# A change to a kernel

A Trainium2 kernel in Tile. Each change is traced through the code before it is run; then its result is given, and at the end why.

## The inputs

From the reference program:

~~~python
D_MODEL = 1024
BATCH = 1
SEQ = 256
DEPTH = 2
N_HEADS_A = 8
HEAD_DIM_A = 64
D_A = N_HEADS_A * HEAD_DIM_A
ATTN_PATTERNS = ((128, 1), (512, 4), (2048, 16))
ATTN_BLOCK = 128
NUM_BUCKETS = 32
MAX_DISTANCE = 2048
N_HEADS_M = 4
HEAD_DIM_M = 128
D_M = N_HEADS_M * HEAD_DIM_M
CONV_K = 4
MLSTM_CHUNK = 128
P_IN = 3 * D_A + 2 * D_M
D_FF = 2816
N_EXPERTS = 8
TOP_K = 2
D_FF_E = 3584
N_DENSE = (DEPTH + 1) // 2
N_MOE = DEPTH // 2
ALPHA = (2.0 * DEPTH) ** 0.25
BETA = (8.0 * DEPTH) ** -0.25
LN_EPS = 1e-5
CONV_CH = D_MODEL // 4
CONV_WIDTH = 31
MOBA_HEADS = 4
MOBA_HEAD_DIM = D_MODEL // 16
MOBA_WIDTH = MOBA_HEADS * MOBA_HEAD_DIM
MOBA_BLOCK = 256
MOBA_TOPK = 3
MOBA_Q_CHUNK = 64
GLA_HEADS = 4
GLA_WIDTH = D_MODEL // 2
GLA_DV = GLA_WIDTH // GLA_HEADS
GLA_DK = GLA_DV // 2
GLA_GATE_RANK = 16
GLA_TAU = 16.0
GLA_CHUNK = 32
MIX_WIDTH = CONV_CH + MOBA_WIDTH + GLA_WIDTH
FFN_CONV_WIDTH = 3
NORM_EPS = 1e-6
NEG_INF = -1e30
COL_A = 2 * CONV_CH
COL_B = 3 * MOBA_WIDTH
def setup_inputs(seed=0):
    out = dict(first_inputs(seed))
    for name, value in second_inputs(seed + 1).items():
        if name != "x":
            out[name + "_2"] = value
    return out
def setup_inputs(seed=0):
    import zlib
    import numpy as np
    out = dict(_drawn_inputs(seed))
    spreads = {}
    factors = {'b_gate': 8.0,
     'conv_b': 2.947,
     'm_norm_g': 6.485,
     'router_b': 7.921,
     'conv_b_2': 2.705,
     'conv_ln_b_2': 6.216,
     'gla_gate_b_2': 2.734,
     'ffn_conv_b_2': 3.057}
    for name, (base, spread) in spreads.items():
        noise = np.random.default_rng([zlib.crc32(name.encode()), seed]).standard_normal(out[name].shape)
        drawn = base * np.exp(spread * noise) if base else spread * noise
        out[name] = __import__('jax').numpy.asarray(drawn.astype(out[name].dtype))
    for name, factor in factors.items():
        out[name] = (out[name] * factor).astype(out[name].dtype)
    return out
~~~

## The kernel

This version passes the check below. Parts that the changes do not touch are left out, as marked.

~~~python
import math
from contextlib import ExitStack, nullcontext
from itertools import islice
import numpy as np
import concourse.bass as bass
import concourse.tile as tile
from concourse import mybir
F32 = mybir.dt.float32
F32R = mybir.dt.float32r
I32 = mybir.dt.int32
U32 = mybir.dt.uint32
AF = mybir.ActivationFunctionType
OP = mybir.AluOpType
AX = mybir.AxisListType
P = 128
D = 1024
KD = D // P
T = 256
TB = T // P
DEPTH = 2
D_A = 512
H_A, HD_A = 8, 64
H_M, HD_M = 4, 128
N_BUCKETS, MAX_DIST = 32, 2048
PATTERNS = ((128, 1), (512, 4), (2048, 16))
D_FF = 2816
N_E, D_E = 8, 3584
SLOTS = 128
ALPHA = (2.0 * DEPTH) ** 0.25
LN_EPS = 1e-5
NORM_EPS = 1e-6
CONV_W = 31
CHUNK = 32
BIG = 1e30
WCOLS = 2048
FIRST_CUTS = [(0, 3), (3, 3), (6, 2)]
RAW, HL = 5, 3
SLOT = 3
LATER = 5
SHIFT = 8
OFFSETS = (40, 8, 16, 24)
SOON, FIRST, LAST = 70, 200, -200
class Pair:
    def __init__(self, hi, lo):
        self.parts = hi, lo
    def tokens(self, b, k):
        return tuple(t[:, b, k] for t in self.parts)
    def row(self, k):
        return tuple(t[:, :, k] for t in self.parts)
    def blocks(self, k0, n, b=slice(None)):
        return tuple(t[:, b, k0:k0 + n] for t in self.parts)
class Weights:
    def __init__(self, name, lead, r0, c0, shape):
        self.name, self.lead, self.r0, self.c0, self.shape = name, lead, r0, c0, shape
    def __getitem__(self, s):
        r, c = s if isinstance(s, tuple) else (s, slice(None))
        r0, r1, _ = r.indices(self.shape[0])
        c0, c1, _ = c.indices(self.shape[1])
        return Weights(self.name, self.lead, self.r0 + r0, self.c0 + c0, (r1 - r0, c1 - c0))
class Store:
    NAMES = ("w_in", "w_gate", "w_br_a", "w_br_m", "w_o", "ffn_w13", "ffn_w2", "exp_w13", "exp_w2",
             "w_in_2", "w_out_2", "ffn_w_up_2", "ffn_w_down_2")
    def __init__(self, nc, data):
        self.data, self.blocks, self.used = data, {}, 0
        self.size = sum(data[n].size for n in self.NAMES)
        self.ap = nc.dram_tensor("in_weights_dram", (self.size,), F32, kind="ExternalInput").ap()
    def matrix(self, name, *lead):
        return Weights(name, lead, 0, 0, self.data[name].shape[len(lead):])
    def block(self, w):
        key = w.name, w.lead, w.r0, w.c0, w.shape
        if key not in self.blocks:
            self.blocks[key] = self.used
            self.used += w.shape[0] * w.shape[1]
        n = w.shape[0] * w.shape[1] // P
        return bass.AP(tensor=self.ap.tensor, offset=self.ap.offset + self.blocks[key], ap=[[n, P], [1, n]])
    def array(self):
        out = np.empty(self.size, np.float32)
        for (name, lead, r0, c0, (r, c)), at in self.blocks.items():
            part = self.data[name][lead][r0:r0 + r, c0:c0 + c]
            out[at:at + r * c] = part.reshape(r // P, P, c).transpose(1, 0, 2).reshape(-1)
        assert self.used == self.size
        return out
class Net:
    def __init__(self, ctx, tc, a):
        self.tc, self.nc, self.a, self.ctx = tc, tc.nc, a, ctx
        nc = self.nc
        pool = lambda name, **k: ctx.enter_context(tc.tile_pool(name=name, **k))
# ... lines 88 to 92 left out
        self.pt = pool("tp", bufs=4, space=bass.MemoryType.PSUM)
        self.places, self.hold = [], []
        self.att = 3
        self.xs = self.xp.tile([P, 2, TB, KD, P], F32R, name="xs")
        self.xT = Pair(self.xs[:, 0], self.xs[:, 1])
        self.X = self.xp.tile([P, TB, D], F32, name="X")
        x = a["x"].rearrange("o (b p) d -> p (o b) d", p=P)
        self.ident = self.cp.tile([P, P], F32, name="ident")
        with tc.high_priority(1000):
            nc.sync.dma_start(self.ident, a["c_ident"])
            for b in range(TB):
# ... lines 104 to 106 left out
        self.nhalf = self.cp.tile([P, 8], F32, name="nhalf")
        nc.vector.memset(self.nhalf, -0.5)
        self.ones = self.cp.tile([P, P], F32, name="ones")
        nc.vector.memset(self.ones, 1.0)
    def mm(self):
        return self.pm.tile([P, 512], F32, name="mm")
    def tp(self):
        return self.pt.tile([P, 512], F32, name="tp")
    def split(self, hi, lo, src, after=None):
        act = self.nc.scalar.copy(hi, src)
        with self.tc.issue_after(after.ins) if after else nullcontext():
            dve = self.nc.vector.tensor_sub(lo, src, hi.bitcast(F32))
        self.last_split = act, dve
        return dve
    def behind(self):
        stack = ExitStack()
        for i in (*self.last_split, self.last_mm):
            stack.enter_context(self.tc.issue_after(i.ins))
        return stack
    def load(self, src, kb, n):
        place = self.places.pop(0) if self.places else None
        raw = place() if place else self.wp.tile([P, WCOLS], F32, name="raw", bufs=RAW)
        with self.tc.high_priority(SOON):
            self.last_load = self.nc.sync.dma_start(raw[:, :kb * n], self.a["weights"].block(src))
        return raw
    def weights(self, src, kb, n):
        raw = self.load(src, kb, n)
        with self.tc.high_priority(SOON):
            hi = self.wp.tile([P, WCOLS + SHIFT], F32R, name="whi")
            lo = self.wp.tile([P, WCOLS + SHIFT], F32R, name="wlo")
            self.split(hi[:, :kb * n], lo[:, :kb * n], raw[:, :kb * n], self.hold.pop(0) if self.hold else None)
        self.last_weights = self.last_split
        def part(k, s=slice(0, n)):
            return tuple(t[:, k * n + s.start:k * n + s.stop] for t in (hi, lo))
        return part
    def scratch(self):
        t = self.wp.tile([P, WCOLS], F32, name="scratch", tag="raw", bufs=RAW)
        return t.rearrange("p (b d) -> p b d", b=TB)
    def mul3(self, out, lhs, rhs, start, stop):
        mm = self.nc.tensor.matmul
        mm(out, lhs[0], rhs[0], start=start, stop=False)
        mm(out, lhs[0], rhs[1], start=False, stop=False)
        self.last_mm = mm(out, lhs[1], rhs[0], start=False, stop=stop)
    def gemm_t(self, w, xT, done, n=256):
        K, N = w.shape
        kb = K // P
        for c in range(0, N, n):
            part = self.weights(w[:, c:c + n], kb, n)
            for f in range(0, n // P, 2):
                bank = self.mm().rearrange("p (f t) -> p f t", t=T)
                for j in range(2):
                    s = slice((f + j) * P, (f + j + 1) * P)
                    for k in range(kb):
                        self.mul3(bank[:, j].rearrange("p (b t) -> p b t", b=TB), part(k, s), xT.row(k),
                                  k == 0, k == kb - 1)
                done(c // P + f, bank)
    def gemm(self, w, xT, kb=4, n=512, cuts=None, tail=2):
        K, N = w.shape
        nn = N // n
        ps = [[self.mm()[:, :n] for _ in range(nn)] for _ in range(TB)]
        cuts = cuts or [(k, kb) for k in range(0, K // P, kb)]
        groups = [[c] for c in cuts[:-tail]] + [cuts[-tail:]]
        first, last = cuts[0][0], sum(cuts[-1]) - 1
        for group in groups:
            work = []
            for k0, m in group:
                part = self.weights(w[k0 * P:(k0 + m) * P, :], m, N)
                work += [(k0 + k, k, part) for k in range(m)]
            for b in range(TB):
                todo = [(j, *w) for j in range(nn) for w in work] if group is groups[-1] else \
                    [(j, *w) for w in work for j in range(nn)]
                for j, kk, k, part in todo:
# ... lines 179 to 181 left out
    def gemm_pair(self, wa, wg, xT):
        ws = [self.weights(w, KD, 256) for w in (wa, wg)]
        banks = []
        for b in range(TB):
            bank = self.mm()
            for j, part in enumerate(ws):
                for k in range(KD):
                    self.mul3(bank[:, j * 256:(j + 1) * 256], xT.tokens(b, k), part(k), k == 0, k == KD - 1)
            banks.append(bank)
        return banks
    def act(self, *args, **kw):
        i = self.nc.scalar.activation(*args, **kw)
        self.last_act = i
        return i
    def new_pair(self, pool, name, n, tags=None):
        tags = tags or (name + "h", name + "l")
        return Pair(*(pool.tile([P, TB, n, P], F32R, name=name + c, tag=g) for c, g in zip("hl", tags)))
    def store(self, pair, k0, src):
        self.split(*pair.blocks(k0, src.shape[1]), src.rearrange("p k (b t) -> p b k t", b=TB))
    def transposed(self, xT, k0, b, src, n=4):
        bank = self.tp()
        for j in range(n):
            self.nc.tensor.transpose(bank[:, j * P:(j + 1) * P], src[:, j * P:(j + 1) * P], self.ident)
        self.split(*xT.blocks(k0, n, b), bank[:, :n * P].rearrange("p (j t) -> p j t", t=P))
    def rsqrt(self, out, var, eps, more=None):
        n = var.shape[1]
        v = self.sp.tile([P, 8], F32, name="rs_in")
        if more is None:
            self.nc.vector.tensor_scalar(v[:, :n], var, eps, None, op0=OP.add)
        else:
            self.nc.vector.tensor_scalar(v[:, :n], var, eps, more, op0=OP.add, op1=OP.add)
        self.last_pow = self.nc.gpsimd.tensor_tensor(out, v[:, :n], self.nhalf[:, :n], op=OP.pow)
    def row_bcast(self, pool, name, src, n, tag=None):
        t = pool.tile([P, n], F32, name=name, tag=tag or name)
        self.nc.gpsimd.dma_start(t, bass.AP(tensor=src.tensor, offset=src.offset, ap=[[0, P], [1, n]]))
        return t
    def rows_into(self, dst, src, queue=None):
        (queue or self.nc.gpsimd).dma_start(dst, bass.AP(tensor=src.tensor, offset=src.offset, ap=[[0, P], [1, dst.shape[1]]]))
    def columns(self, pool, name, rows):
        out, steps = self.column_steps(pool, name, rows)
        for load, turn in steps:
            turn(load())
        return out
    def column_steps(self, pool, name, rows):
        n = sum(r.shape[0] for r in rows)
        out = pool.tile([P, n], F32, name=name)
# ... lines 228 to 230 left out
        for c0 in range(0, n, P):
            part = flat[c0:c0 + P]
            m = len(part)
            def load(part=part, m=m):
                raw = self.sp.tile([P, P], F32, name="rows")
                i = 0
                while i < m:
                    r, r0 = part[i]
                    j = i
                    while j < m and part[j][0] is r:
                        j += 1
                    self.nc.gpsimd.dma_start(raw[i:j], r[r0:r0 + j - i])
                    i = j
                return raw
            def turn(raw, c0=c0, m=m):
                bank = self.tp()
                self.nc.tensor.transpose(bank[:, :m], raw[:m], self.ident[:m, :m])
                self.nc.vector.tensor_copy(out[:, c0:c0 + m], bank[:, :m])
            steps.append((load, turn))
        return out, steps
    def first_xT(self):
        xT = self.xT
        for b in range(TB):
            for k in range(0, KD, 4):
                self.transposed(xT, k, b, self.X[:, b, k * P:(k + 4) * P])
        return xT
    def moments(self, b, mv=None):
        nc, X = self.nc, self.X
        st = self.sp.tile([P, 2, 6], F32, name="ln_st")
        for j in range(2):
            nc.vector.bn_stats(st[:, j], X[:, b, j * 512:(j + 1) * 512])
        if mv is None:
            mv = self.sp.tile([P, 2], F32, name="ln_mv")
        nc.vector.bn_aggr(mv, st)
        return mv
    def layer_norm(self, G, B, b, xT=None, mv=None):
        nc, X = self.nc, self.X
        if mv is None:
            mv = self.moments(b)
        rs = self.sp.tile([P, 1], F32, name="ln_rs")
        self.rsqrt(rs, mv[:, 1:2], LN_EPS)
        for j in range(2):
            s = slice(j * 512, (j + 1) * 512)
            nc.vector.scalar_tensor_tensor(X[:, b, s], X[:, b, s], mv[:, 0:1], G[:, s], op0=OP.subtract, op1=OP.mult)
            nc.vector.scalar_tensor_tensor(X[:, b, s], X[:, b, s], rs, B[:, s], op0=OP.mult, op1=OP.add)
            if xT is not None:
                self.transposed(xT, 4 * j, b, X[:, b, s])
    def rms(self, G, b, out, xT=None, store=None):
        nc, X = self.nc, self.X
        ss = self.sp.tile([P, 2], F32, name="rms_ss")
        for j in range(2):
            s = slice(j * 512, (j + 1) * 512)
            nc.scalar.activation(out[:, s], X[:, b, s], AF.Square, scale=1.0 / math.sqrt(D), accum_out=ss[:, j:j + 1])
        rs = self.sp.tile([P, 1], F32, name="rms_rs")
        self.rsqrt(rs, ss[:, 0:1], NORM_EPS, ss[:, 1:2])
        for j in range(2):
            s = slice(j * 512, (j + 1) * 512)
            nc.vector.scalar_tensor_tensor(out[:, s], X[:, b, s], rs, G[:, s], op0=OP.mult, op1=OP.mult)
            if xT is not None:
                self.transposed(xT, 4 * j, b, out[:, s])
            if store is not None:
                nc.sync.dma_start(store[:, s], out[:, s])
    def residual(self, ps, b, alpha):
        for j in range(2):
            s = slice(j * 512, (j + 1) * 512)
            if alpha == 1.0:
                self.nc.vector.tensor_add(self.X[:, b, s], self.X[:, b, s], ps[b][j])
            else:
                self.nc.vector.scalar_tensor_tensor(self.X[:, b, s], self.X[:, b, s], alpha, ps[b][j],
                                                    op0=OP.mult, op1=OP.add)
    def bias_rows(self, pool):
        nc, a = self.nc, self.a
        rb = pool.tile([N_BUCKETS + 1, H_A], F32, name="rb")
        nc.vector.memset(rb, 1.0)
        nc.gpsimd.dma_start(rb[:N_BUCKETS], a["rel_bias"])
        hot = pool.tile([N_BUCKETS + 1, 384], F32, name="hot", tag="att_p", bufs=self.att)
        nc.gpsimd.dma_start(hot, a["c_bucket"])
        J = pool.tile([P, P], F32, name="J", tag="att_pT", bufs=self.att)
        nc.gpsimd.dma_start(J, a["c_flip"])
        def rest():
            bank = self.tp()
            nc.tensor.matmul(bank[:H_A, :384], rb, hot, start=True, stop=True)
            row = pool.tile([H_A, 384], F32, name="row", tag="att_p", bufs=self.att)
            nc.vector.tensor_scalar(row, bank[:H_A, :384], -1.0, None, op0=OP.mult)
            dr = self.dram.tile([H_A, 384], F32, name="rowd")
            nc.gpsimd.dma_start(dr, row)
            hank = [pool.tile([P, 4, T], F32, name="hank", tag=g) for g in ("yah", "yal")]
            for i, t in enumerate(hank):
                nc.gpsimd.dma_start(t, bass.AP(tensor=dr.tensor, offset=dr.offset + i * 4 * 384,
                                               ap=[[1, P], [384, 4], [1, T]]))
            return J, hank
        return rest
    def bias_table(self, J, hank):
        nc = self.nc
        for h in range(0, H_A, 2):
            bank = self.tp()
            nc.tensor.matmul(bank, J, hank[h // 4][:, h % 4:h % 4 + 2].rearrange("p h k -> p (h k)"), start=True, stop=True)
            nc.scalar.copy(self.Tb[:, h:h + 2].rearrange("p h k -> p (h k)"), bank)
    def softmax_pair(self, pool, qT, kT, blk, biases):
        nc = self.nc
        S = [self.tp() for _ in range(2)]
# ... lines 332 to 336 left out
        for i in range(2):
            p = pool.tile([P, 384], F32, name="att_p", bufs=self.att)
            nc.vector.tensor_add(p[:, 0:128], S[i][:, 0:128], biases[i][:, 128:256])
            nc.vector.tensor_add(p[:, 128:384], S[i][:, 128:384], biases[i])
            mn = pool.tile([P, 2], F32, name="att_mn", bufs=4)
# ... lines 342 to 345 left out
    def exp_head(self, p, mn, den):
        nc = self.nc
        nc.scalar.activation(p[:, 0:128], p[:, 0:128], AF.Exp, bias=mn[:, 0:1], scale=-1.0, accum_out=den[:, 0:1])
        self.last_exp = nc.scalar.activation(p[:, 128:384], p[:, 128:384], AF.Exp, bias=mn[:, 1:2], scale=-1.0,
                                             accum_out=den[:, 1:2])
    def transpose_p(self, pool, p):
        nc = self.nc
        bank = self.tp()
        for j in range(3):
            nc.tensor.transpose(bank[:, j * P:(j + 1) * P], p[:, j * P:(j + 1) * P], self.ident)
        pT = pool.tile([P, 3, P], F32, name="att_pT", bufs=self.att)
        nc.scalar.copy(pT.rearrange("p j q -> p (j q)"), bank[:, :384])
        return pT
    def dilated(self, pool, qT, kT, v, yT):
        nc = self.nc
        Y = None
        for blk in range(H_A // 2):
            heads = self.softmax_pair(pool, qT, kT, blk, [self.Tb[:, 2 * blk + i] for i in range(2)])
            pTs = []
            for p, mn in heads:
                den = pool.tile([P, 2], F32, name="att_den", bufs=4)
# ... lines 367 to 372 left out
            if blk % 2 == 0:
                Y = self.tp().rearrange("p (b t) -> p b t", t=T)
# ... lines 375 to 381 left out
    def mlstm_conv(self, pool, prm, xm):
        nc = self.nc
        cw = lambda j, h: prm[:, 16 + j * 4 + h:17 + j * 4 + h]
        xc = pool.tile([P, H_M, T], F32, name="t4a")
# ... lines 386 to 391 left out
        sg = pool.tile([P, H_M * T], F32, name="sg", tag="t4b")
# ... lines 393 to 397 left out
    def mlstm(self, pool, par, xm, xc, zg):
# ... lines 399 to 401 left out
        A, B = self.rank2
        qk = pool.tile([P, 2, H_M, T], F32, name="mqk")
        vT = pool.tile([P, H_M, T], F32, name="vT", tag="t4b")
# ... lines 405 to 412 left out
        v1 = pool.tile([P, TB, H_M, HD_M + 1], F32, name="v1")
# ... lines 414 to 423 left out
        kt = pool.tile([P, H_M, P], F32, name="kw")
# ... lines 425 to 429 left out
        R = pool.tile([4, 4, T], F32, name="rows4")
# ... lines 431 to 441 left out
        m1 = pool.tile([4, 1], F32, name="m1")
# ... lines 443 to 448 left out
        iw = pool.tile([4, P], F32, name="iw")
# ... lines 450 to 453 left out
        emn = pool.tile([P, TB, 4], F32, name="emn")
        nc.vector.tensor_copy(emn.rearrange("p b h -> p (b h)"), ep[:, :8])
        Dx = pool.tile([P, TB, H_M, P], F32, name="t4c")
# ... lines 457 to 466 left out
        qs = pool.tile([P, H_M, P], F32, name="qs")
# ... lines 468 to 470 left out
        C = pool.tile([P, H_M, HD_M + 1], F32, name="Cst")
# ... lines 472 to 476 left out
        st = pool.tile([P, TB, H_M, P], F32, name="t4a")
# ... lines 478 to 484 left out
        ym = pool.tile([P, TB, H_M, HD_M], F32, name="ym", tag="t4c")
        yT = self.new_pair(pool, "ym", 4, ("xm", "t4b"))
        for b in range(TB):
            banks = []
            den = pool.tile([P, H_M], F32, name="m_den", bufs=2)
            mv = pool.tile([P, H_M, 2], F32, name="m_mv", bufs=2)
            for h in range(0, H_M, 2):
# ... lines 492 to 499 left out
                for j in range(2):
                    s6 = pool.tile([P, 6], F32, name="m_s6", bufs=4)
# ... lines 502 to 505 left out
            var = pool.tile([P, H_M], F32, name="m_var", bufs=2)
            nc.vector.tensor_mul(var, mv[:, :, 1], den)
            nc.vector.tensor_mul(var, var, den)
            rs = pool.tile([P, H_M], F32, name="m_rs", bufs=2)
# ... lines 510 to 518 left out
    def mixer_params(self, l):
        nc, a, pool = self.nc, self.a, self.b1p
        rows = lambda t: t.rearrange("(r c) -> r c", c=P)
        prm, ((load, turn),) = self.column_steps(pool, "prm", [rows(a["b_gate"][l]),
                                                               a["conv_w"][l].rearrange("j (b c) -> (j b) c", c=P),
                                                               rows(a["conv_b"][l])])
        par = {"prm": prm}
        raw = load()
        wm = par["wm"] = pool.tile([P, 3, H_M, P], F32, name="wm")
# ... lines 528 to 530 left out
        w8 = pool.tile([P, 12, 8], F32, name="wif8")
        nc.gpsimd.dma_start(w8, a["w_if"][l].rearrange("(b p) e -> p b e", p=P))
        wif = par["wif"] = pool.tile([P, 12, 36], F32, name="wif")
        nc.vector.memset(wif, 0.0)
        bif = par["bif"] = pool.tile([36, 1], F32, name="bif")
        for i in range(2):
            nc.gpsimd.dma_start(bif[32 * i:32 * i + 4], a["b_if"][l, 4 * i:4 * i + 4].rearrange("(h o) -> h o", o=1))
        def gates():
            for i in range(2):
                nc.vector.tensor_copy(wif[:, :, 32 * i:32 * i + 4], w8[:, :, 4 * i:4 * i + 4])
        return par, lambda: turn(raw), gates
    def mixer(self, l, xT, par):
        nc, a, tc = self.nc, self.a, self.tc
        w_in = a["weights"].matrix("w_in", l)
        with tc.tile_pool(name=f"mix{l}", bufs=1) as pool:
            zg = pool.tile([P, TB, D_A], F32, name="zg")
# ... lines 547 to 551 left out
            xm = pool.tile([P, H_M, 3 + T], F32, name="xm")
# ... lines 553 to 568 left out
            qT = pool.tile([P, 4, T], F32, name="a_q")
            kT = pool.tile([P, 4, T], F32, name="a_k")
            v = pool.tile([P, TB, D_A], F32, name="a_v", tag="rows4")
# ... lines 572 to 582 left out
            gate_m = pool.tile([P, 8, T], F32, name="gate_m", tag="mqk")
            gates = [pool.tile([P, 4, T], F32, name="gate_a", tag=g) for g in ("t4a", "v1")]
            gates += [gate_m[:, 0:4], gate_m[:, 4:8]]
            def gate_out(f, bank):
                for j in range(2):
                    nc.scalar.activation(gates[f // 4][:, f % 4 + j], bank[:, j], AF.Identity,
                                         bias=prm[:, f + j:f + j + 1])
            self.gemm_t(a["weights"].matrix("w_gate", l), xT, gate_out)
            G = self.row_bcast(pool, "G", a["ln_g"][l, 0], D, tag="a_q")
            B = self.row_bcast(pool, "B", a["ln_b"][l, 0], D, tag="a_k")
# ... lines 593 to 596 left out
            def branch(i):
                def out(f, bank):
                    g = gates[2 * i + f // 4][:, f % 4:f % 4 + 2]
                    nc.vector.tensor_mul(g, g, bank)
                    if i:
                        g0 = gates[f // 4][:, f % 4:f % 4 + 2]
                        nc.vector.tensor_add(g0, g0, g)
                        self.store(mT, f, g0)
                return out
# ... lines 606 to 614 left out
    def ffn(self, xT):
# ... lines 616 to 618 left out
        with tc.tile_pool(name="ffn", bufs=1) as pool:
            hT = self.new_pair(pool, "h", nb)
            for f in range(0, nb, 2):
                s = pool.tile([P, 2, T], F32, name="sil", bufs=2)
# ... lines 623 to 631 left out
                def out(_, bank):
                    nc.vector.tensor_mul(s, s, bank)
                    self.store(hT, f, s)
                self.gemm_t(wg, xT, out)
            G = self.row_bcast(pool, "G", a["ln_g"][0, 1], D)
            B = self.row_bcast(pool, "B", a["ln_b"][0, 1], D)
# ... lines 638 to 644 left out
    def router_params(self):
        nc, a = self.nc, self.a
        self.rw = self.cp.tile([P, KD, N_E], F32, name="rw8")
        nc.gpsimd.dma_start(self.rw, a["router_w"][0].rearrange("(k p) e -> p k e", p=P))
        self.rb8 = self.row_bcast(self.cp, "rb8", a["router_b"][0], N_E)
        self.strict = self.cp.tile([P, P], F32, name="strict")
        nc.gpsimd.dma_start(self.strict, a["c_strict"])
        self.iota = self.cp.tile([P, SLOTS], F32, name="iota")
        nc.gpsimd.dma_start(self.iota, a["c_iota"])
    def router(self, pool, xT):
        nc = self.nc
        rw2 = self.sp.tile([P, KD, 2, N_E], F32R, name="rw2", tag="rows")
        with self.tc.issue_after(self.last_weights[0].ins), self.tc.issue_after(self.last_weights[1].ins):
            self.split(rw2[:, :, 0], rw2[:, :, 1], self.rw)
        rb, strict, iota = self.rb8, self.strict, self.iota
        gate = pool.tile([P, TB, N_E], F32, name="r_gate")
        sel = pool.tile([P, TB, N_E], F32, name="r_sel")
        rank = pool.tile([P, TB, N_E], F32, name="r_rank")
        for b in range(TB):
# ... lines 664 to 670 left out
            lg = pool.tile([P, N_E], F32, name="r_lg", bufs=2)
            nc.vector.tensor_add(lg, both[:, 0], rb)
            nc.vector.tensor_add(lg, lg, both[:, 1])
            top = pool.tile([P, 8], F32, name="r_top", bufs=2)
            nc.vector.max(top, lg)
            ix = pool.tile([P, 8], U32, name="r_ix", bufs=2)
            nc.vector.max_index(ix, top, lg)
            fx = pool.tile([P, 8], F32, name="r_fx", bufs=2)
            nc.vector.tensor_copy(fx, ix)
            w = pool.tile([P, 2], F32, name="r_w", bufs=2)
            e = pool.tile([P, 1], F32, name="r_e", bufs=2)
# ... lines 682 to 686 left out
            s2 = pool.tile([P, 2, N_E], F32, name="r_s2", bufs=2)
# ... lines 688 to 699 left out
        top = pool.tile([1, 8], F32, name="r_cmax")
        cnt = pool.tile([1, 8], F32, name="r_cnt")
        nc.vector.tensor_copy(cnt, rp[0:1, 16:24])
        nc.vector.max(top, cnt)
        most = pool.tile([1, 8], I32, name="r_most")
        nc.vector.tensor_copy(most, top)
        return gate, sel, rank, iota, most
    def place(self, pool, pair, sel, rank, iota):
        nc = self.nc
        pl = pool.tile([P, TB, 2, SLOTS], F32R, name="place", bufs=1)
        for j in range(2):
            e = 2 * pair + j
            for b in range(TB):
                self.last_place = nc.vector.tensor_scalar(pl[:, b, j], iota, rank[:, b, e:e + 1], sel[:, b, e:e + 1],
                                                          op0=OP.is_equal, op1=OP.mult)
        return pl
    def place_t(self, pool, pl):
        nc = self.nc
        plT = pool.tile([SLOTS, 2, T], F32R, name="placeT", bufs=2)
        bank = self.tp()
        for j in range(2):
            for b in range(TB):
                o = (j * TB + b) * P
                nc.tensor.transpose(bank[:, o:o + P], pl[:, b, j].bitcast(F32), self.ident)
        nc.scalar.copy(plT.rearrange("p j t -> p (j t)"), bank)
        return plT
    def gather(self, pl, Xs, xg, ks):
        nc = self.nc
        for k in ks:
            for i in range(2):
                bank = self.tp()
                for kk in range(2):
                    f = slice((k + kk) * P, (k + kk + 1) * P)
                    for b in range(TB):
                        nc.tensor.matmul(bank[:, kk * 256:kk * 256 + 256], Xs[i][:, b, f],
                                         pl[:, b].rearrange("p j s -> p (j s)"), start=b == 0, stop=b == TB - 1)
                dst = xg[i][:, k:k + 2].rearrange("p k j s -> p (k j s)")
                if i:
                    nc.vector.tensor_copy(dst, bank)
                else:
                    nc.scalar.copy(dst, bank)
    def experts(self, pool, Xs, gate, sel, rank, iota, later=None, first=True):
        nc, a = self.nc, self.a
        pairs, nk, half = {}, D_E // P, [None]
        def prepare(pair, ks=range(0, KD, 2)):
            pl = self.place(pool, pair, sel, rank, iota)
            n, at = 2 * KD * SLOTS, OFFSETS[pair]
            xg = [pool.tile([P, n + max(OFFSETS) + 8], F32R, name=name)[:, at:at + n].rearrange(
                "p (k j s) -> p k j s", k=KD, j=2) for name in ("xgh", "xgl")]
            self.gather(pl, Xs, xg, ks)
            pairs[pair] = xg, pl, self.place_t(pool, pl) if len(ks) == KD // 2 else None
        def rest():
            xg, pl, _ = pairs[0]
            self.gather(pl, Xs, xg, range(4, KD, 2))
            pairs[0] = xg, pl, self.place_t(pool, pl)
        def up(e, c):
            w13, xg, j = a["weights"].matrix("exp_w13", 0, e), pairs[e // 2][0], e % 2
            bank = self.mm()
            for k0 in range(0, KD, 4):
                if k0 and half[0]:
                    half.pop(0)()
                    half.append(None)
                part = self.weights(w13[k0 * P:(k0 + 4) * P, c:c + 512], 4, 512)
                for k in range(4):
                    kk = k0 + k
                    self.mul3(bank, (xg[0][:, kk, j], xg[1][:, kk, j]), part(k), kk == 0, kk == KD - 1)
            return bank
        def turn(s):
            bank = self.tp()
            for i in range(4):
                nc.tensor.transpose(bank[:, i * P:(i + 1) * P], s[:, i * P:(i + 1) * P], self.ident)
            h = pool.tile([P, 2, 4, SLOTS], F32R, name="e_h", bufs=2)
            self.split(h[:, 0], h[:, 1], bank.rearrange("p (i s) -> p i s", s=SLOTS))
            return h
        def down(e, c, h, ps):
            w2 = a["weights"].matrix("exp_w2", 0, e)
            k0 = c // P
            cuts = [(0, 2), (2, 2)]
            if e == N_E - 1 and k0 + 4 == nk:
                cuts = [(0, 2), (2, 1), (3, 1)]
            for k1, m in cuts:
                r = (k0 + k1) * P
                part = self.weights(w2[r:r + m * P], m, D)
                for k in range(m):
                    i = k1 + k
                    for n in range(2):
                        self.mul3(ps[n], (h[:, 0, i], h[:, 1, i]), part(k, slice(n * 512, (n + 1) * 512)),
                                  k0 + i == 0, k0 + i == nk - 1)
        def finish(e, ps):
            plT, j = pairs[e // 2][2], e % 2
            last = e == N_E - 1
            def ready(n):
                tags = ("e_sil", "e_sil") if last and n else ("e_yh", "e_yl")
                y = [pool.tile([SLOTS, 512], F32R, name="e_y", tag=g, bufs=1 + (g == "e_sil")) for g in tags]
                self.split(*y, ps[n])
                return y
            def add(n, b, yh, yl):
                out = self.tp()
                t, s = slice(b * P, (b + 1) * P), slice(n * 512, (n + 1) * 512)
                nc.tensor.matmul(out, plT[:, j, t], yh, start=True, stop=False)
                nc.tensor.matmul(out, plT[:, j, t], yl, start=False, stop=True)
                nc.vector.scalar_tensor_tensor(self.X[:, b, s], out, gate[:, b, e:e + 1], self.X[:, b, s],
                                               op0=OP.mult, op1=OP.add)
            if last:
                ys = [ready(n) for n in range(2)]
                for b in range(TB):
                    for n in range(2):
                        add(n, b, *ys[n])
            else:
                for n in range(2):
                    y = ready(n)
                    for b in range(TB):
                        add(n, b, *y)
            if later:
                later(e)
        prepare(0, range(0, 4, 2))
        half[0] = rest
        if first:
            self.hold = [None, self.last_place, self.last_place]
        last, done, ps = None, None, None
        for e in range(N_E):
# ... lines 821 to 825 left out
            for c in range(0, D_E, 512):
                s = pool.tile([SLOTS, 512], F32, name="e_sil", bufs=2)
# ... lines 828 to 840 left out
                last = e, c, s
                if later and c == 2048 and e > LATER:
                    later(e)
        with self.tc.high_priority(FIRST):
            h = turn(last[2])
        down(*last[:2], h, ps)
        finish(N_E - 1, ps)
    def moe(self, xT):
        nc, a, tc = self.nc, self.a, self.tc
        with tc.tile_pool(name="moe", bufs=1) as pool:
            gate, sel, rank, iota, most = self.router(pool, xT)
            Xs = [self.xs[:, i].rearrange("p b k t -> p b (k t)") for i in range(2)]
            for b in range(TB):
                for j in range(2):
                    h = slice(j * 512, (j + 1) * 512)
                    self.split(Xs[0][:, b, h], Xs[1][:, b, h], self.X[:, b, h])
            for b in range(TB):
                nc.scalar.mul(self.X[:, b], self.X[:, b], ALPHA)
            steps = []
            def later(e):
                if e == LATER:
                    steps.extend(self.block2_consts())
                for turn in [t for t in steps if t[0] is None]:
                    turn[2](turn[1])
                    steps.remove(turn)
                for i in range(min(2, len(steps)) if e >= LATER else 0):
                    load, turn = steps[i]
                    steps[i] = (None, load(), turn)
            def spare(pool, name, bufs=1):
                return lambda: pool.tile([P, WCOLS], F32, name="early", tag=name, bufs=bufs)
            kinds = {"e": spare(pool, "slot", SLOT), "g": spare(pool, "ln_gb"), "c": spare(self.b2p, "consts2"),
                     "d": spare(self.b2p, "gains2"), ".": None}
            turns = ".eee..gcd" + "....eeegcd" * 24 + "....eeeg" * 9 + "....eee" * 3
            self.places = [kinds[k] for k in turns]
            self.experts(pool, Xs, gate, sel, rank, iota, later)
            self.places = []
            gb = pool.tile([P, 2, D], F32, name="ln_gb")
            G, B = gb[:, 0], gb[:, 1]
            with tc.issue_after(self.last_load.ins):
                self.rows_into(G, a["ln_g"][1, 1], nc.sync)
                self.rows_into(B, a["ln_b"][1, 1], nc.sync)
                self.next_gains(0, nc.sync)
            with tc.high_priority(FIRST):
                mv = self.moments(0)
            n = nc.values_load(most[0:1, 0:1], min_val=0, max_val=T)
            with tc.If(n > SLOTS):
                rank2 = pool.tile([P, TB, N_E], F32, name="r_rank2")
                nc.vector.tensor_scalar(rank2, rank, -float(SLOTS), None, op0=OP.add)
                self.experts(pool, Xs, gate, sel, rank2, iota, first=False)
                self.moments(0, mv)
            with tc.high_priority(FIRST):
                for b in range(TB):
                    self.layer_norm(G, B, b, mv=None if b else mv)
    def conformer_conv(self, pool, hp, prm):
        nc = self.nc
        cw = lambda j, c: prm[:, 2 * j + c:2 * j + c + 1]
        o = 2 * CONV_W
        acc = pool.tile([P, 2, T], F32, name="cf_acc")
        for c in range(2):
            nc.vector.tensor_scalar(acc[:, c], hp[:, c, 0:T], cw(0, c), prm[:, o + c:o + c + 1], op0=OP.mult, op1=OP.add)
        todo = iter([(j, c) for j in range(1, CONV_W) for c in range(2)])
        def more(n):
            for j, c in islice(todo, n):
                nc.vector.scalar_tensor_tensor(acc[:, c], hp[:, c, j:j + T], cw(j, c), acc[:, c], op0=OP.mult, op1=OP.add)
        return acc, more
    def conformer_norm(self, pool, acc, prm, yT):
# ... lines 907 to 913 left out
        xn = pool.tile([P, TB, 2 * P], F32, name="cf_xn")
        for b in range(TB):
            src = tk[:, b * 256:(b + 1) * 256]
            s6 = pool.tile([P, 6], F32, name="cf_s6", bufs=2)
            mv = pool.tile([P, 2], F32, name="cf_mv", bufs=2)
            rs = pool.tile([P, 1], F32, name="cf_rs", bufs=2)
            nc.vector.bn_stats(s6, src)
            nc.vector.bn_aggr(mv, s6)
            self.rsqrt(rs, mv[:, 1:2], LN_EPS)
            nc.vector.tensor_scalar(xn[:, b], src, mv[:, 0:1], rs, op0=OP.subtract, op1=OP.mult)
        bk = self.tp()
        for c in range(2):
# ... lines 926 to 933 left out
    def moba(self, pool, qT, kT, v):
        nc = self.nc
        den = pool.tile([P, 4, TB], F32, name="mb_den")
        O = self.tp().rearrange("p (b h e) -> p b h e", b=TB, h=4)
# ... lines 938 to 948 left out
    def moba_norm(self, pool, den, O, g, yT):
        nc = self.nc
        nc.vector.reciprocal(den, den)
        sq = pool.tile([P, 8, 64], F32, name="mb_sq", tag="g_sq")
        nc.scalar.activation(sq.rearrange("p c e -> p (c e)"), O.rearrange("p b h e -> p (b h e)"), AF.Square, scale=0.125)
        ss = pool.tile([P, 8], F32, name="mb_ss")
        nc.vector.tensor_reduce(ss, sq, axis=AX.X, op=OP.add)
        dn = pool.tile([P, TB, 4], F32, name="mb_dn")
# ... lines 957 to 960 left out
        rs = pool.tile([P, 8], F32, name="mb_rs")
# ... lines 962 to 973 left out
    def gla_decay(self, pool, gtok, gw, prm):
# ... lines 975 to 979 left out
        gT = pool.tile([16, T], F32, name="g_gT", tag="cf_xn")
# ... lines 981 to 984 left out
        xb = pool.tile([P, 2 * T], F32, name="g_xb")
# ... lines 986 to 988 left out
        ax = pool.tile([P, 2 * T], F32, name="g_ax")
# ... lines 990 to 999 left out
        eG = pool.tile([P, 2, T], F32, name="g_eG")
# ... lines 1001 to 1006 left out
    def gla(self, pool, qk, v, decay, gain, more):
# ... lines 1008 to 1021 left out
        kt = pool.tile([P, TB, 2 * P], F32, name="g_kt")
        nc.scalar.copy(kt.rearrange("p b f -> p (b f)"), bank)
        nck = T // CHUNK
        S = pool.tile([P, 2, nck, P], F32, name="g_S")
# ... lines 1026 to 1041 left out
        yc = pool.tile([P, TB, 4 * P], F32, name="g_y")
        for hh in range(2):
# ... lines 1044 to 1046 left out
            for b in range(TB):
                t = slice(b * P, (b + 1) * P)
                for c in range(2):
                    i = (b * 2 + c) * P
                    nc.tensor.matmul(bank[:, i:i + P], kg[r, c, t], qg[r, c, t], start=True, stop=True)
            nc.vector.copy_predicated(self.attn[:, hh], self.gmask, bank)
            O = self.tp()
            for b in range(TB):
                for c in range(2):
                    h, i = 2 * c + hh, (b * 2 + c) * P
                    nc.tensor.matmul(O[:, i:i + P], self.attn[:, hh, i:i + P], v[:, b, h * P:(h + 1) * P],
                                     start=True, stop=False)
                    for g in range(4):
                        k = b * 4 + g
                        nc.tensor.matmul(O[g * CHUNK:(g + 1) * CHUNK, i:i + P], qg[r, c, k * CHUNK:(k + 1) * CHUNK],
                                         S[r, c, k], start=False, stop=True)
            sq = pool.tile([P, 4, P], F32, name="g_sq")
            nc.scalar.activation(sq.rearrange("p h e -> p (h e)"), O, AF.Square, scale=1.0 / math.sqrt(P))
            more((8, 4)[hh])
            ss = pool.tile([P, 4], F32, name="g_ss", bufs=2)
            nc.vector.tensor_reduce(ss, sq, axis=AX.X, op=OP.add)
            rs = pool.tile([P, 4], F32, name="g_rs", bufs=2)
# ... lines 1069 to 1076 left out
    def mixer2(self, l):
        nc, a, tc = self.nc, self.a, self.tc
        prm = self.par2[l][0]
        G, mg, gg, gw = self.gains
        w = a["weights"].matrix("w_in_2", l)
        with tc.tile_pool(name=f"mix2{l}", bufs=1) as pool:
            hT = self.xT
            hn = self.scratch()
            with tc.high_priority(FIRST):
                for b in range(TB):
                    self.rms(G, b, hn[:, b], hT)
            yT = self.new_pair(pool, "y", KD)
            gtok = pool.tile([P, TB, 16], F32, name="gtok")
            vg = pool.tile([P, TB, 512], F32, name="g_v")
            ps = self.gemm(w[:, 1792:2320], hT, n=264, cuts=FIRST_CUTS, tail=3)
            for b in range(TB):
                nc.scalar.copy(vg[:, b, 0:264], ps[b][0])
                nc.scalar.copy(vg[:, b, 264:512], ps[b][1][:, 0:248])
                nc.scalar.copy(gtok[:, b], ps[b][1][:, 248:264])
            hp = pool.tile([P, 2, CONV_W - 1 + T], F32, name="hp")
            nc.vector.memset(hp[:, :, 0:CONV_W - 1], 0.0)
            hv = hp[:, :, CONV_W - 1:]
            def conv_in(f, bank):
                if f == 0:
                    nc.scalar.copy(hv, bank)
                else:
                    sg = pool.tile([P, 2, T], F32, name="sg")
                    self.act(sg, bank, AF.Sigmoid)
                    nc.vector.tensor_mul(hv, hv, sg)
            self.gemm_t(w[:, 0:512], hT, conv_in)
            cy, more = self.conformer_conv(pool, hp, prm)
            more(6)
            decay = self.gla_decay(pool, gtok, gw, prm)
            more(6)
            qk = pool.tile([P, 2, 2, T], F32, name="g_qk")
            self.gemm_t(w[:, 1280:1792], hT, lambda f, bank: nc.scalar.copy(qk[:, f // 2], bank))
            yc = self.gla(pool, qk, vg, decay, gg, more)
            qT = pool.tile([P, 2, T], F32, name="b_q")
            kT = pool.tile([P, 2, T], F32, name="b_k")
            self.gemm_t(w[:, 512:768], hT, lambda f, bank: nc.scalar.mul(qT, bank, -0.125))
            self.gemm_t(w[:, 768:1024], hT, lambda f, bank: nc.scalar.copy(kT, bank))
            vb = pool.tile([P, TB, 256], F32, name="b_v")
            ps = self.gemm(w[:, 1024:1280], hT, kb=8, n=256, tail=1)
            for b in range(TB):
                nc.scalar.copy(vb[:, b], ps[b][0])
            heads = self.moba(pool, qT, kT, vb)
            ps = self.gemm(w[:, 2320:2832], hT)
            rg = pool.tile([P, TB, 512], F32, name="rg")
# ... lines 1125 to 1138 left out
    def ffn2(self, l):
        nc, a, tc = self.nc, self.a, self.tc
        G = self.gain
# ... lines 1142 to 1144 left out
        with tc.tile_pool(name=f"ffn2{l}", bufs=1) as pool:
# ... lines 1146 to 1153 left out
            def conv(f, bank, y):
                for j in range(2):
                    c = lambda i: prm[:, i * 44 + f + j:i * 44 + f + j + 1]
                    nc.scalar.activation(y[:, j], bank[:, j], AF.Identity, bias=c(3), scale=c(2))
                    nc.vector.scalar_tensor_tensor(y[:, j, 1:], bank[:, j, :T - 1], c(1), y[:, j, 1:], op0=OP.mult, op1=OP.add)
                    nc.vector.scalar_tensor_tensor(y[:, j, 2:], bank[:, j, :T - 2], c(0), y[:, j, 2:], op0=OP.mult, op1=OP.add)
            for f in range(0, nb, 2):
                s = pool.tile([P, 2, T], F32, name="sil", bufs=2)
                g = pool.tile([P, 2, T], F32, name="gat", bufs=2)
                wa, wg = w[:, f * P:(f + 2) * P], w[:, D_FF + f * P:D_FF + (f + 2) * P]
                def up(_, bank):
                    conv(f, bank, s)
                    nc.scalar.activation(s, s, AF.Silu)
                def out(_, bank):
                    conv(nb + f, bank, g)
                    nc.vector.tensor_mul(s, s, g)
                    self.store(uT, f, s)
                if f == 0:
                    u = pool.tile([P, TB, 512], F32, name="u", tag="u")
# ... lines 1173 to 1188 left out
    def block1_consts(self, pool):
        nc, a = self.nc, self.a
        lmask = self.sp.tile([P, P], F32, name="lmask", tag="rows")
        nc.gpsimd.dma_start(lmask, a["c_lmask"])
        self.masks = pool.tile([P, 2, P], F32R, name="masks")
        def masks():
            nc.scalar.copy(self.masks[:, 0], self.ident)
            nc.scalar.copy(self.masks[:, 1], lmask)
        A = pool.tile([36, T], F32, name="rank2_a")
        B = pool.tile([36, H_M, T], F32, name="rank2_b")
# ... lines 1199 to 1203 left out
        self.rst128 = pool.tile([4, T], F32, name="rst128")
        nc.vector.memset(self.rst128, 1.0)
        nc.vector.memset(self.rst128[:, 0:T:P], 0.0)
        self.Tb = pool.tile([P, H_A, T], F32, name="Tb")
        return masks
    def block2_consts(self):
        nc, a, pool = self.nc, self.a, self.b2p
        c = pool.tile([P, WCOLS], F32, name="consts2")
        self.causal, self.rst32 = c[:, 0:T], c[:, T:3 * T]
        self.attn = c[:, 768:1792].rearrange("p (h c) -> p h c", h=TB)
        self.gains2 = pool.tile([P, WCOLS], F32, name="gains2")
# ... lines 1215 to 1217 left out
        self.gmask = pool.tile([P, 4 * P], U32, name="gmask")
# ... lines 1219 to 1231 left out
    def next_gains(self, l, queue=None):
        a, t = self.a, self.gains2
        gw = t[0:16, 1792:2048]
        self.nc.gpsimd.dma_start(gw, a["gla_gate_w_2"][l])
        self.gains = t[:, 0:D], t[:, D:D + 256], t[:, D + 256:1792], gw
        for dst, name in zip(self.gains, ("norm_mix_g_2", "moba_out_g_2", "gla_out_g_2")):
            self.rows_into(dst, a[name][l], queue)
    def run(self, out, stop=None, start=0):
        nc, tc = self.nc, self.tc
        o = out.rearrange("o (b p) d -> p (o b) d", p=P)
        self.dram = self.ctx.enter_context(tc.tile_pool(name="dram", bufs=1, space=bass.MemoryType.DRAM))
        def dump():
            for b in range(TB):
                nc.sync.dma_start(o[:, b], self.X[:, b])
        with tc.tile_pool(name="b1", bufs=1) as pool:
# ... lines 1247 to 1261 left out
        with tc.tile_pool(name="b2", bufs=1) as self.b2p:
# ... lines 1263 to 1269 left out
        with tc.tile_pool(name="fin", bufs=1) as pool:
            G = self.row_bcast(pool, "G", self.a["final_g_2"], D)
            y = pool.tile([P, TB, D], F32, name="y_out")
            for b in range(TB):
                self.rms(G, b, y[:, b], store=o[:, b])
def constants():
# ... lines 1276 to 1291 left out
    key = np.arange(T)[None, :]
# ... lines 1293 to 1295 left out
    return {
# ... lines 1297 to 1304 left out
        "c_gmask": np.tile(((s <= t) & (s // CHUNK == t // CHUNK)).astype(np.uint32), (1, 4)),
    }
def build(tc, a, out, stop=None):
    with ExitStack() as ctx:
        Net(ctx, tc, a).run(out, stop)
_INS = ["x", "rel_bias", "w_in", "w_gate", "b_gate", "conv_w", "conv_b", "w_qk_m", "w_v_m", "w_if", "b_if",
# ... lines 1311 to 1314 left out
def kernel(**inputs):
# ... lines 1316 to 1322 left out
    for n, v in data.items():
        arrays[f"in_{n}_dram"] = v
        a[n] = nc.dram_tensor(f"in_{n}_dram", v.shape, mybir.dt.from_np(v.dtype), kind="ExternalInput").ap()
    out = nc.dram_tensor("out_0_dram", (1, T, D), F32, kind="ExternalOutput").ap()
# ... lines 1327 to 1332 left out
~~~

## The check

Each version is built for the chip and then run in the instruction-level simulator with its race detector on. The run must end, and the outputs must be finite and agree with the reference within bounds. A version can fail by a data race, a semaphore race, a deadlock, NaN or inf, wrong values, a read of memory that it has not written, or a refusal by the build. The simulator fills memory that was never written with NaN and refuses most reads of bytes that still belong to an earlier tile. Tile gives a tile its slot at its first write; tiles of one tag take their slots in the order in which the code first writes them, while other ready work may be reordered; a deadlock over slots is found when the kernel is built.

## Change 1, to the kernel above

~~~diff
--- before.py
+++ after.py
@@ -92,6 +92,7 @@
         self.pm = pool("mm", bufs=4, space=bass.MemoryType.PSUM)
         self.pt = pool("tp", bufs=4, space=bass.MemoryType.PSUM)
         self.places, self.hold = [], []
+        self.kept, self.raws = {}, {}
         self.att = 3
         self.xs = self.xp.tile([P, 2, TB, KD, P], F32R, name="xs")
         self.xT = Pair(self.xs[:, 0], self.xs[:, 1])
@@ -130,7 +131,10 @@
             self.last_load = self.nc.sync.dma_start(raw[:, :kb * n], self.a["weights"].block(src))
         return raw
     def weights(self, src, kb, n):
-        raw = self.load(src, kb, n)
+        key = src.name, src.lead, src.r0, src.c0, src.shape
+        if key in self.kept:
+            return self.kept.pop(key)
+        raw = self.raws.pop(key, None) or self.load(src, kb, n)
         with self.tc.high_priority(SOON):
             hi = self.wp.tile([P, WCOLS + SHIFT], F32R, name="whi")
             lo = self.wp.tile([P, WCOLS + SHIFT], F32R, name="wlo")
@@ -139,6 +143,12 @@
         def part(k, s=slice(0, n)):
             return tuple(t[:, k * n + s.start:k * n + s.stop] for t in (hi, lo))
         return part
+    def ahead(self, src, kb, n, split):
+        key = src.name, src.lead, src.r0, src.c0, src.shape
+        if split:
+            self.kept[key] = self.weights(src, kb, n)
+        else:
+            self.raws[key] = self.load(src, kb, n)
     def scratch(self):
         t = self.wp.tile([P, WCOLS], F32, name="scratch", tag="raw", bufs=RAW)
         return t.rearrange("p (b d) -> p b d", b=TB)
@@ -888,9 +898,17 @@
                 nc.vector.tensor_scalar(rank2, rank, -float(SLOTS), None, op0=OP.add)
                 self.experts(pool, Xs, gate, sel, rank2, iota, first=False)
                 self.moments(0, mv)
+            k, m = FIRST_CUTS[0]
+            first = a["weights"].matrix("w_in_2", 0)[k * P:(k + m) * P, 1792:2320], m, 528
+            hn = self.scratch()
+            self.ahead(*first, split=False)
             with tc.high_priority(FIRST):
                 for b in range(TB):
                     self.layer_norm(G, B, b, mv=None if b else mv)
+                    self.rms(self.gains[0], b, hn[:, b], self.xT)
+                    if b == 0:
+                        with tc.issue_after(self.last_split[0].ins), tc.issue_after(self.last_split[1].ins):
+                            self.ahead(*first, split=True)
     def conformer_conv(self, pool, hp, prm):
         nc = self.nc
         cw = lambda j, c: prm[:, 2 * j + c:2 * j + c + 1]
@@ -1081,10 +1099,11 @@
         w = a["weights"].matrix("w_in_2", l)
         with tc.tile_pool(name=f"mix2{l}", bufs=1) as pool:
             hT = self.xT
-            hn = self.scratch()
-            with tc.high_priority(FIRST):
-                for b in range(TB):
-                    self.rms(G, b, hn[:, b], hT)
+            if l:
+                hn = self.scratch()
+                with tc.high_priority(FIRST):
+                    for b in range(TB):
+                        self.rms(G, b, hn[:, b], hT)
             yT = self.new_pair(pool, "y", KD)
             gtok = pool.tile([P, TB, 16], F32, name="gtok")
             vg = pool.tile([P, TB, 512], F32, name="g_v")
~~~

### Trace

**1. The hunks.**
- `__init__`: two empty dicts, `kept` and `raws`.
- `weights`: forms `key`, returns a kept `part` if present, else `raw = self.raws.pop(key, None) or self.load(...)`. Tags `raw`, `whi`, `wlo`.
- `ahead`: new. It stores a loaded raw tile, or a split pair.
- `moe`: after the `If`, one `scratch` tile (tag `raw`), an early load of `w_in_2[0]` rows 0:384, columns 1792:2320, `rms` per block into `self.xT` (the bytes of `xs`), and an early split after b = 0. Tags `rms_ss`, `rs_in`, `rms_rs`, PSUM `tp`.
- `mixer2`: scratch and `rms` are dropped for l = 0.

**2. Does the key match?** In `moe`, `matrix("w_in_2", 0)[0:384, 1792:2320]` gives `("w_in_2", (0,), 0, 1792, (384, 528))`. In `mixer2`, `w[:, 1792:2320]` has shape (1024, 528) and c0 = 1792. `gemm` calls `self.weights(w[k0 * P:(k0 + m) * P, :], m, N)` with cut (0, 3), giving r0 = 0, c0 = 1792, shape (384, 528), N = 528. The keys are equal. The other cuts have r0 = 384 and 768 and load normally. For l = 1 `lead` is (1,), so nothing stale is returned. The width 3 × 528 = 1584 fits `WCOLS` = 2048. `Store.block` registers each block once under its key, so `used == size` is unaffected.

**3. The `or` on a tile.** In `ahead(split=True)`, `kept` is empty and `raws.pop` returns the tile `raw`, so Python takes its truth value. If it is true, the early tile is split. If it were false, a second load would follow and the first tile would have no reader, with values still right. Whether the tile class refuses a truth test is builder behaviour that the printed lines do not show, and the Trainium skill does not say. In every other call that reaches it, `pop` returns `None` and `load` runs as before.

**4. Which pool does the early load use?** `self.places = []` stands directly after the first `experts` call, and the call inside the `If` does not refill it. So `place` is `None` and the load takes `self.wp.tile(..., name="raw", bufs=RAW)`. `wp` is created in the left-out lines of `__init__`; `weights` uses it from every phase, so it outlives the `moe` pool. The kept `whi` and `wlo` tiles come from the same pool. `hold` got three entries at `first=True` and was emptied by the first three `weights` calls.

**5. Tag `raw`, five slots.** `hn` is created first, but the first write in code order is the DMA into `raw`, then `nc.scalar.activation(out[:, s], X[:, b, s], AF.Square, ...)` into `hn[:, 0]`. All earlier `raw` tiles have their readers before or inside the `If`, and none of those depends on the new code. The early tile is freed by the split after b = 0, and `hn` by the transposes of b = 1. Next come cuts (3, 3) and (6, 2), so at most four of these tiles are alive against five slots. No cycle forms on this tag.

**6. Tags `whi`, `wlo`.** With `tail=3`, `groups` is `[cuts[-3:]]`, and the last group loops j outside, so the passing code already holds all three pairs alive together. The change adds no fourth pair: the kept pair is cut (0, 3) itself, written earlier. Its slot needs the readers of older pairs to finish, and these are expert matmuls that precede the `If` end. Between the early split and its use, no other `weights` call is printed; `run` is partly left out, and `mixer2(0)` is taken to follow `moe` as the residual stream `X` requires.

**7. `issue_after` edges: a cycle?** After `rms` for b = 0, `last_split` is the split in `transposed(xT, 4, 0, ...)`. The early split's `scalar.copy` is queued behind its ScalarE half and `tensor_sub` behind its VectorE half. That transposed split depends on `layer_norm`, `rms` and a `tp` bank, none of which reads `whi`. The early split depends on the DMA and on a free slot from step 6. The edges point backwards in code order. `router` uses the same nested form, but what closes the question is the direction of the edges.

**8. Who writes `self.gains[0]`?** `self.next_gains(0, nc.sync)` sets `self.gains` and issues `rows_into(dst, a[name][l], queue)` into `t[:, 0:D]` of `gains2`, earlier in `moe` and outside the `If`. `gains2` was created in `block2_consts` during `later(5)`. The new read `G[:, s]`, columns 0:512 and 512:1024, comes after that write in code order on the same tile, so it is a tracked read after write. It is `norm_mix_g_2[0]`, the same gain that `mixer2(0)` unpacked as `G`.

**9. Overwriting `xs`.** `Xs` views `self.xs[:, i]`, and `gather` reads it, in the main pass and inside the `If`. `rms` now writes `xT.blocks(4 * j, 4, b)`, which is `xs[:, 0/1, b, 0:4]` and `[4:8]`. These writes stand after the `If` block, which is scheduled as a unit, and after all gathers in code order. For b = 0, 1 and j = 0, 1 all of `xs` is rewritten before `gemm` reads `xT.tokens`. The removed block in `mixer2` made the same writes with the same dependencies, so no wait is lost.

**10. Values.** Old order: norm 0, norm 1, rms 0, rms 1. New order: norm 0, rms 0, norm 1, rms 1. `rms` reads only `X[:, b, s]`, and `layer_norm(b)` writes only `X[:, b, s]`, so each block sees its finished norm. `hn` is viewed as `[P, 2, 1024]`, and each half is written by `Square`, overwritten by the scaled row, then transposed. `X` is left unchanged for the later residual. A write to `X` between `moe` and `mixer2(0)` could only sit in the left-out lines of `run`.

**11. Small tiles and PSUM.** Sequence in `sp`: `ln_rs`, `rs_in`, `rms_ss`, `rs_in`, `rms_rs` for b = 0, then `ln_st`, `ln_mv` and the same for b = 1. The outer `mv` is last read in `layer_norm` of b = 0, before the second `ln_mv` is written. `rs_in` is read by the GpSimd `pow` right after its write. Each tile dies before the next of its tag appears, so even one slot resolves in code order. The four `tp` banks are each written by TensorE, read by ScalarE, then by VectorE, whose `tensor_sub` needs `hi` and so follows the copy. No other `tp` bank is held at that point. No new tag and no larger tile is added, so space does not grow.

**12. Forecast.** No fault follows from the printed lines. The riskiest new access is the kept `whi`/`wlo` pair read in `mixer2(0)`, closed by the equal key in `self.weights(w[k0 * P:(k0 + m) * P, :], m, N)` and by `tail=3` already needing three pairs. Next is the rewrite of `xs`, closed by its place after `with tc.If(n > SLOTS)`. The open doubt is the truth test in step 3, which would be a refusal at build. The version should pass.

Verdict before the run: it passes the check (chance of passing: 80 in 100).

### Result

The version passed the check. It also gave the right result on a Trainium2 chip.

## Why change 1 passed

A near version deadlocked:

~~~text
DeadlockException: Deadlock detected!
Tile raw_13003 (needed by I-12967, BassTileConditionalBlock from kernel.py::902) is waiting for a slot of tag 'raw' (without tag= or offset=, a tile's tag is its name) of pool 'w' (bufs=5); only 2 of that tag's slots are held (by raw_12913, raw_12915), but this control-flow block can't start until as many are free as its body uses.
If the tiles on a line above must be live at the same time, raise bufs= for their tag or give some of them another tag.
  line 1346, in kernel: with tile.TileContext(nc) as tc:
~~~

From that version to this one:

~~~diff
--- before.py
+++ after.py
@@ -749,5 +749,5 @@
                 else:
                     nc.scalar.copy(dst, bank)
-    def experts(self, pool, Xs, gate, sel, rank, iota, later=None, first=True, end=None):
+    def experts(self, pool, Xs, gate, sel, rank, iota, later=None, first=True):
         nc, a = self.nc, self.a
         pairs, nk, half = {}, D_E // P, [None]
@@ -855,6 +855,4 @@
             h = turn(last[2])
         down(*last[:2], h, ps)
-        if end:
-            end()
         finish(N_E - 1, ps)
     def moe(self, xT):
@@ -885,10 +883,6 @@
             turns = ".eee..gcd" + "....eeegcd" * 24 + "....eeeg" * 9 + "....eee" * 3
             self.places = [kinds[k] for k in turns]
-            def end():
-                self.places = []
-                w = a["weights"].matrix("w_in_2", 0)[:, 1792:2320]
-                for i, (k, m) in enumerate(FIRST_CUTS):
-                    self.ahead(w[k * P:(k + m) * P, :], m, 528, i == 0)
-            self.experts(pool, Xs, gate, sel, rank, iota, later, end=end)
+            self.experts(pool, Xs, gate, sel, rank, iota, later)
+            self.places = []
             gb = pool.tile([P, 2, D], F32, name="ln_gb")
             G, B = gb[:, 0], gb[:, 1]
@@ -905,9 +899,15 @@
                 self.experts(pool, Xs, gate, sel, rank2, iota, first=False)
                 self.moments(0, mv)
-            self.hn = self.scratch()
+            k, m = FIRST_CUTS[0]
+            first = a["weights"].matrix("w_in_2", 0)[k * P:(k + m) * P, 1792:2320], m, 528
+            hn = self.scratch()
+            self.ahead(*first, split=False)
             with tc.high_priority(FIRST):
                 for b in range(TB):
                     self.layer_norm(G, B, b, mv=None if b else mv)
-                    self.rms(self.gains[0], b, self.hn[:, b], self.xT)
+                    self.rms(self.gains[0], b, hn[:, b], self.xT)
+                    if b == 0:
+                        with tc.issue_after(self.last_split[0].ins), tc.issue_after(self.last_split[1].ins):
+                            self.ahead(*first, split=True)
     def conformer_conv(self, pool, hp, prm):
         nc = self.nc
~~~

The exposed place was tag `raw` (`RAW` = 5) at `with tc.If(n > SLOTS)`. The body calls `self.experts` with `self.places` empty, so every load inside it takes a `raw` slot. The deciding rule comes from the message: the block "can't start until as many are free as its body uses".

In the near version `end()` ran before the `If` and called `self.ahead(..., i == 0)` for all three `FIRST_CUTS`. Cut (0, 3) was split at once, which freed its raw tile. Cuts (3, 3) and (6, 2) stayed in `self.raws` until `gemm` in `mixer2`, after the `If`. They are the only tiles named `raw` that are written before the block and read after it, which matches the two that the message names, `raw_12913` and `raw_12915`. With 2 of 5 slots held, 3 were free, too few for I-12967, and the readers that would release them stood behind that block. Tile found the deadlock while building, so no program resulted.

This version writes `self.ahead(*first, split=False)` and `hn = self.scratch()` after the `If`. Tiles of one tag are first written in code order, so neither holds a slot when the block starts. Afterwards, up to the first `gemm` of `mixer2`, `raw` takes the early tile, `hn` and two cuts, four tiles for five slots. The kept `whi`/`wlo` pair is also written after the block; whether it alone would have blocked the `If` was not run.

The trace in hindsight. Step 5 decided it, in part: it put the new `raw` tiles behind all readers "before or inside the `If`", but never stated the block's demand for free slots. Its count of four against five is right, yet does not cover that risk: two held slots deadlocked the near version.

Step 11's order "`ln_rs`, `rs_in`, `rms_ss`, `rs_in`, `rms_rs`" is false: first writes go `rs_in`, `ln_rs`, `rms_ss`, `rs_in`, `rms_rs`.

The result settles step 3's doubt: the truth test is not refused, though which branch of `or` ran is not shown. Steps 4, 6 and 10 rested on left-out lines (`wp`, the slots of `whi`/`wlo`, `run`); the pass bears them out.

To carry over. When a load is moved earlier in a kernel that has a `tc.If` block, check whether its tile is written before the block and last read after it while the body uses the same tag. A count below `bufs` is not enough, because, as the message puts it for tag `raw`, the block "can't start until as many are free as its body uses".
